# A change to a kernel

A Trainium2 kernel in Tile. Each change is traced through the code before it is run; then its result is given, and at the end why.

## The inputs

From the reference program:

~~~python
D_MODEL = 1024
BATCH = 1
SEQ = 512
DEPTH = 2
GRID_W = 64
CTX_LEN = 256
HEAD_DIM = 128
A_HEADS = 4
A_KV_HEADS = 2
B_HEADS = 4
B_KV_HEADS = 2
Q_WIDTH = (A_HEADS + B_HEADS) * HEAD_DIM
KV_WIDTH = 2 * (A_KV_HEADS + B_KV_HEADS) * HEAD_DIM
BLOCK = 128
WINDOW = 128
ROPE_THETA = 10000.0
FNET_GROUPS = 4
D_FF = 2816
CONV_W = 3
N_MOD = 6
N_ATTN_LAYERS = (DEPTH + 1) // 2
N_FOURIER_LAYERS = DEPTH // 2
EPS = 1e-6
kernel_name = "hybrid_dit_attn_fnet_convffn"
F32 = jnp.float32
_drawn_inputs = setup_inputs
def setup_inputs(seed: int = 0) -> dict:
    key = jax.random.key(seed)
    ks = jax.random.split(key, 17)
    def nrm(k, shape, scale):
        return jax.random.normal(k, shape, F32) * scale
    return {
        "x": nrm(ks[0], (BATCH, SEQ, D_MODEL), 1.0),
        "c": nrm(ks[1], (BATCH, D_MODEL), 1.0),
        "ctx": nrm(ks[2], (BATCH, CTX_LEN, D_MODEL), 1.0),
        "c_ctx": nrm(ks[3], (D_MODEL,), 1.0),
        "mod_w": nrm(ks[4], (DEPTH, D_MODEL, N_MOD * D_MODEL), 0.5 * D_MODEL ** -0.5),
        "mod_b": nrm(ks[5], (DEPTH, N_MOD * D_MODEL), 0.02),
        "norm_g": 1.0 + nrm(ks[6], (DEPTH, 4, D_MODEL), 0.02),
        "attn_w_in": nrm(ks[7], (N_ATTN_LAYERS, D_MODEL, Q_WIDTH + KV_WIDTH), D_MODEL ** -0.5),
        "attn_w_out": nrm(ks[8], (N_ATTN_LAYERS, Q_WIDTH, D_MODEL), Q_WIDTH ** -0.5),
        "q_norm_g": 1.0 + nrm(ks[9], (N_ATTN_LAYERS, HEAD_DIM), 0.02),
        "k_norm_g": 1.0 + nrm(ks[10], (N_ATTN_LAYERS, HEAD_DIM), 0.02),
        "sink": nrm(ks[11], (N_ATTN_LAYERS, B_HEADS), 0.5),
        "fourier_w_out": nrm(ks[12], (N_FOURIER_LAYERS, D_MODEL, D_MODEL), D_MODEL ** -0.5),
        "ffn_w_up": nrm(ks[13], (DEPTH, D_MODEL, 2 * D_FF), D_MODEL ** -0.5),
        "ffn_conv_w": nrm(ks[14], (DEPTH, CONV_W, 2 * D_FF), CONV_W ** -0.5),
        "ffn_conv_b": nrm(ks[15], (DEPTH, 2 * D_FF), 0.02),
        "ffn_w_down": nrm(ks[16], (DEPTH, D_FF, D_MODEL), D_FF ** -0.5),
    }
def setup_inputs(seed=0):
    import zlib
    import numpy as np
    out = dict(_drawn_inputs(seed))
    spreads = {}
    factors = {'norm_g': 3.229, 'q_norm_g': 8.0, 'k_norm_g': 8.0, 'sink': 64.0, 'ffn_conv_b': 5.395}
    for name, (base, spread) in spreads.items():
        noise = np.random.default_rng([zlib.crc32(name.encode()), seed]).standard_normal(out[name].shape)
        drawn = base * np.exp(spread * noise) if base else spread * noise
        out[name] = __import__('jax').numpy.asarray(drawn.astype(out[name].dtype))
    for name, factor in factors.items():
        out[name] = (out[name] * factor).astype(out[name].dtype)
    return out
~~~

## The kernel

This version passes the check below. Parts that the changes do not touch are left out, as marked.

~~~python
import math
from contextlib import ExitStack, contextmanager
import numpy as np
import concourse.bass as bass
import concourse.tile as tile
from concourse import mybir
from concourse._compat import with_exitstack
F32 = mybir.dt.float32
F32R = mybir.dt.float32r
BF16 = mybir.dt.bfloat16
I32 = mybir.dt.int32
AF = mybir.ActivationFunctionType
ALU = mybir.AluOpType
AX = mybir.AxisListType
PSUM = bass.MemoryType.PSUM
P = 128
D = 1024
KC = D // P
T = 512
TT = T // P
HT = T // 2
TC = 256
NK = TC + T
DFF = 2816
NF = DFF // P
GROUPS = [(0, 8), (8, 6), (14, 8)]
FIRST = 3
SUMS = [5, 7]
SEVEN = [(5, 6, 8, 10, 12, 14, 15, 17, 18, 20), (8, 9, 11, 12, 14, 15, 17, 18, 20)]
NSKEW = [6, 5]
EPS = 1e-6
SCALE = P ** -0.5
NEG = -1e30
SK = 4
SW = 1
SWEEP = [3, 6]
EARLY_D = 7
GP = [1, 1]
BP = [4, 1]
WARM = 22
HOT = [5, 3]
HOT2 = [2, 2, 2]
START = ("M0 W0 X0 M1 B0 W1 F00 X1 F10 M2 W2 M3 F01 F11 F20 W3 F21 M4 R2 F30 F31 F02 W4 F12 F22 F32 M5 W5 F40 "
         "F41 M6 F42 W6 F50 F52 W7 F60 M7 F62 F51 F61 F70 F71 F72")
FILL = [[1, 0, 1, 2, 3, 2, 1, 2],
# ... lines 46 to 52 left out
C_C, C_CC, C_MB, C_NG, C_CW, C_CB = 0, 8, 16, 112, 176, 440
C_SINK, C_ALL = 528, 532
K_ID, K_SEL, K_QD, K_ALL = 0, 128, 256, 260
@with_exitstack
def kernel_body(ctx: ExitStack, tc: tile.TileContext, a):
    nc = tc.nc
    V, S, G, PE, SY = nc.vector, nc.scalar, nc.gpsimd, nc.tensor, nc.sync
    cnt = [0]
    nbufs = {}
    def mk(pool, shape, dt=F32, tag=None, bufs=1):
        cnt[0] += 1
        n = nbufs.setdefault((id(pool), tag), (pool, bufs))[1]
        return pool.tile(shape, dt, tag=tag, name=f"{tag}_{cnt[0]}", bufs=n)
    @contextmanager
    def later(n):
        p = tc.cur_priority
        tc.cur_priority = p + n
        yield
        tc.cur_priority = p
    def f(ap):
        return ap.bitcast(F32)
    def mm3(out, ah, al, bh, bl, start, stop, skip=False):
        i = PE.matmul(out, lhsT=ah, rhs=bh, start=start, stop=False, skip_group_check=skip)
        PE.matmul(out, lhsT=ah, rhs=bl, start=False, stop=False, skip_group_check=skip)
        return i, PE.matmul(out, lhsT=al, rhs=bh, start=False, stop=stop, skip_group_check=skip)
    def follow(i, j):
        tc.add_manual_dep(i.ins, j.ins.name, mybir.DependencyInfo(
            mybir.DependencyClass.NoSync, mybir.DependencyReason.DATA), reason="order")
    fences = {}
    def fence():
        fences.clear()
        for i in nc.cur_bb.bb.instructions:
            fences[i.engine] = i.name
    def held(i):
        if i.ins.engine in fences:
            tc.add_manual_dep(i.ins, fences[i.ins.engine], mybir.DependencyInfo(
                mybir.DependencyClass.NoSync, mybir.DependencyReason.DATA), reason="fence")
    def split(h, l, src, eng=V):
        i = S.copy(out=h, in_=src), eng.tensor_tensor(out=l, in0=src, in1=f(h), op=ALU.subtract)
        for j in i:
            held(j)
    cp = ctx.enter_context(tc.tile_pool(name="cp", bufs=1))
    wp = ctx.enter_context(tc.tile_pool(name="wp", bufs=1))
    def raw(shape, src):
        t = mk(wp, shape, F32, "raw", 3)
        SY.dma_start(out=t, in_=src)
        return t
    def wpair(shape):
        return mk(wp, shape, F32R, "wh", 5), mk(wp, shape, F32R, "wl", 5)
# ... lines 102 to 105 left out
    yT = mk(cp, [P, KC, T], F32, "yT")
# ... lines 107 to 116 left out
    def ng(l, i):
        return cols[:, C_NG + (l * 4 + i) * KC:C_NG + (l * 4 + i + 1) * KC]
    def newton(y, v, t):
        V.tensor_tensor(out=t, in0=y, in1=y, op=ALU.mult)
        V.scalar_tensor_tensor(out=t, in0=t, scalar=-0.5, in1=v, op0=ALU.mult, op1=ALU.mult)
        V.scalar_tensor_tensor(out=y, in0=t, scalar=1.5, in1=y, op0=ALU.add, op1=ALU.mult)
    def rsqrt(y, v, t):
        V.tensor_scalar(out=t.bitcast(I32), in0=v.bitcast(I32), scalar1=1, scalar2=None, op0=ALU.logical_shift_right)
        V.tensor_scalar(out=y.bitcast(I32), in0=t.bitcast(I32), scalar1=-1.0, scalar2=float(0x5F3759DF),
                        op0=ALU.mult, op1=ALU.add)
        for _ in range(3):
            newton(y, v, t)
    W4 = HT // 4
    def busy(ps, src, n):
        for _ in range(n):
            PE.matmul(ps[:32, :src.shape[1]], lhsT=ones32, rhs=src, start=True, stop=True)
    def stat_add(ps, sq, n, first, last):
        w = n // 4
        for j in range(4):
            PE.matmul(ps[32 * j:32 * j + 32, :w], lhsT=ones32, rhs=sq[:, j * w:(j + 1) * w], start=first, stop=last)
    def rstd(ps):
        w = ps.shape[1]
        v, t, r = (mk(cp, [P, W4], F32, "st_" + c, 2)[:, :w] for c in "vtr")
        S.activation(out=r, in_=ps, func=AF.Abs_reciprocal_sqrt, bias=eps, scale=1.0 / D)
        V.tensor_scalar(out=v, in0=ps, scalar1=1.0 / D, scalar2=EPS, op0=ALU.mult, op1=ALU.add)
        V.tensor_tensor(out=t, in0=r, in1=r, op=ALU.mult)
        V.scalar_tensor_tensor(out=t, in0=t, scalar=-0.5, in1=v, op0=ALU.mult, op1=ALU.mult)
        V.scalar_tensor_tensor(out=v, in0=t, scalar=1.5, in1=r, op0=ALU.add, op1=ALU.mult)
        return v
    def stat_all(ps, sq, first, last):
        PE.matmul(ps[:, :HT], lhsT=ones32[:, :1].to_broadcast([P, P]), rhs=sq, start=first, stop=last)
    def rstd_all(ps):
        ps = ps[:, :HT]
        r, t, v = (mk(cp, [P, HT], F32, "md_t", 4) for _ in range(3))
        R = mk(cp, [P, HT], F32, "Rs", 3)
        S.activation(out=r, in_=ps, func=AF.Abs_reciprocal_sqrt, bias=eps, scale=1.0 / D)
        S.activation(out=v, in_=ps, func=AF.Identity, bias=eps, scale=1.0 / D)
        V.tensor_tensor(out=t, in0=r, in1=r, op=ALU.mult)
        V.scalar_tensor_tensor(out=t, in0=t, scalar=-0.5, in1=v, op0=ALU.mult, op1=ALU.mult)
        V.scalar_tensor_tensor(out=R, in0=t, scalar=1.5, in1=r, op0=ALU.add, op1=ALU.mult)
        return R
    def spread(r, pps, tag="misc"):
        Rs = mk(cp, [P, HT], F32, "Rs", 3)
        V.tensor_tensor(out=Rs.rearrange("p (j w) -> p j w", j=4), in0=r.unsqueeze(1).to_broadcast([P, 4, W4]),
                        in1=con[:, K_QD:K_QD + 4].unsqueeze(2).to_broadcast([P, 4, W4]), op=ALU.mult)
        R = mk(pps, [P, T], F32, tag, 2)
        PE.matmul(R[:, :HT], lhsT=con[:, K_SEL:K_SEL + P], rhs=Rs, start=True, stop=True)
        S.copy(out=Rs, in_=R[:, :HT])
        return Rs
    def stat_bcast(ps, pps, tag="misc"):
        return spread(rstd(ps[:, :W4]), pps, tag)
    def mod_tiles(items, R, kept=None):
        for i, (h, l, src, am, bm) in enumerate(items):
            t = mk(cp, [P, HT], F32, "md_t", 4) if kept is None else kept[i]
            if i % 2:
                G.tensor_tensor(out=t, in0=src, in1=R, op=ALU.mult)
                S.activation(out=t, in_=t, func=AF.Identity, bias=bm, scale=am)
                S.copy(out=h, in_=t)
                V.tensor_tensor(out=l, in0=t, in1=f(h), op=ALU.subtract)
            else:
                V.scalar_tensor_tensor(out=t, in0=src, scalar=am, in1=R, op0=ALU.mult, op1=ALU.mult)
                S.activation(out=h, in_=t, func=AF.Identity, bias=bm, scale=1.0)
                V.scalar_tensor_tensor(out=l, in0=t, scalar=bm, in1=f(h), op0=ALU.add, op1=ALU.subtract)
                if kept is not None:
                    with later(100):
                        S.activation(out=t, in_=t, func=AF.Identity, bias=bm, scale=1.0)
    halves = [slice(0, HT), slice(HT, T)]
    class YStat:
        def __init__(self, pool=None, direct=1):
            self.pool = pool
            self.direct = direct
            self.acc = None
            self.n = [0, 0]
            self.ps = {}
            self.last = {0: [], 1: []}
        def add(self, pps, src, hs):
            sl = slice(hs[0] * HT, (hs[-1] + 1) * HT)
            n = self.n[hs[0]]
            for h in hs:
                self.n[h] += 1
            if self.acc is None:
                self.acc = (mk(self.pool, [P, T], F32, "acc") if self.pool else mk(cp, [P, D], F32, "gacc"))[:, :T]
            if n == 0:
                S.activation(out=self.acc[:, sl], in_=src, func=AF.Square)
                return
            if not (self.direct > 1 and n == KC - 1 and hs == [1]):
                self.sq = mk(cp, [P, T], F32, "sq", 2)
            sq = self.sq
            S.activation(out=sq[:, sl], in_=src, func=AF.Square)
            if n < KC - self.direct:
                G.tensor_tensor(out=self.acc[:, sl], in0=self.acc[:, sl], in1=sq[:, sl], op=ALU.add)
                return
            for h in hs:
                self.last[h].append(sq)
        def sums_all(self, pps, h):
            ps = mk(pps, [P, T], F32, "misc", 2)
            stat_all(ps, self.acc[:, halves[h]], True, False)
            stat_all(ps, self.last[h][0][:, halves[h]], False, True)
            return ps
        def sums(self, pps, h):
            for i, sqs in self.last.items():
                if sqs:
                    self.ps[i] = mk(pps, [P, T], F32, "misc", 2)
                    stat_add(self.ps[i], self.acc[:, halves[i]], HT, True, False)
                for sq in sqs:
                    stat_add(self.ps[i], sq[:, halves[i]], HT, False, sq is sqs[-1])
            self.last = {0: [], 1: []}
            return self.ps[h]
    def x_update(h, l, gi, R, k, eng=None):
        hs = halves[h]
        t = mk(cp, [P, HT], F32, "md_t", 4)
        m = V.scalar_tensor_tensor(out=t, in0=yT[:, k, hs], scalar=der[:, l, gi, k:k + 1], in1=R, op0=ALU.mult,
                               op1=ALU.mult)
        return m, (eng or (G if k % 2 else V)).tensor_tensor(out=xT[:, k, hs], in0=xT[:, k, hs], in1=t, op=ALU.add)
    def remod(h, am, bm, R, ks=range(KC)):
        hs = halves[h]
        mod_tiles([(hh[:, k, hs], hl[:, k, hs], xT[:, k, hs], am[:, k:k + 1], bm[:, k:k + 1]) for k in ks], R,
                  [yT[:, k, hs] for k in ks])
    def boundary(ys, h, l, gi, pps, nxt=None, out=None):
        hs = halves[h]
        R = stat_bcast(ys.sums(pps, h), pps)
        ps = mk(pps, [P, T], F32, "misc", 2) if nxt else None
        for k in range(KC):
            x_update(h, l, gi, R, k)
            if nxt:
                sq = mk(cp, [P, T], F32, "sq", 2)
                S.activation(out=sq[:, :HT], in_=xT[:, k, hs], func=AF.Square)
                stat_add(ps, sq, HT, k == 0, k == KC - 1)
            elif k % 2:
                SY.dma_start(out=out[:, k - 1:k + 1, hs], in_=xT[:, k - 1:k + 1, hs])
            if k % 2:
                yield
        if nxt:
            R = stat_bcast(ps, pps)
            for k in range(0, KC, 2):
                remod(h, *nxt, R, (k, k + 1))
                yield
    class Plain:
        def __init__(self):
            self.acc = yT[:, 0, :]
            self.last = yT[:, KC - 1, :]
        def tiles(self, ys, h, l, gi, pps, am, urgent=False):
            hs = halves[h]
            ps = ys.sums(pps, h)
            if urgent:
                warm = mk(pps, [P, T], F32, "mm", 6)
                for s, n in zip(halves, HOT2):
                    busy(warm, ys.sq[:, s], n)
            R = stat_bcast(ps, pps)
            if urgent:
                busy(warm, R, HOT2[2])
            yield
            for k in range(KC):
                i = x_update(h, l, gi, R, k)
                if urgent and k == 1:
                    follow(i[0], j)
                j = i[1]
                x = xT[:, k, hs]
                S.activation(out=hh[:, k, hs], in_=x, func=AF.Copy, scale=am[:, k:k + 1])
                V.scalar_tensor_tensor(out=hl[:, k, hs], in0=x, scalar=am[:, k:k + 1], in1=f(hh[:, k, hs]),
                                       op0=ALU.mult, op1=ALU.subtract)
                sq = self.acc[:, hs] if k == 0 else self.last[:, hs] if k == KC - 1 else mk(cp, [P, T], F32, "sq", 2)[
                    :, :HT]
                S.activation(out=sq, in_=x, func=AF.Square)
                if 0 < k < KC - 1:
                    G.tensor_tensor(out=self.acc[:, hs], in0=self.acc[:, hs], in1=sq, op=ALU.add)
                if k % 2:
                    yield
        def columns(self, h, pps):
            ps = mk(pps, [P, T], F32, "misc", 2)
            for i in range(2):
                t = 2 * h + i
                for n, s in enumerate((self.acc, self.last)):
                    PE.matmul(ps[:, 2 * i:2 * i + 2], lhsT=s[:, t * P:(t + 1) * P], rhs=ones32[:, :2], start=n == 0,
                              stop=n == 1)
            return rstd(ps[:, :4])
        def rows(self, h, pps):
            ps = mk(pps, [P, T], F32, "misc", 2)
            stat_add(ps, self.acc[:, halves[h]], HT, True, False)
            stat_add(ps, self.last[:, halves[h]], HT, False, True)
            return rstd(ps[:, :W4])
    def derive(l, v):
        if v in (1, 4):
            V.scalar_tensor_tensor(out=der[:, l, v // 2, :], in0=mods[:, l, v, :], scalar=1.0, in1=ng(l, v // 2),
                                   op0=ALU.add, op1=ALU.mult)
        elif v in (2, 5):
            n = v // 2 + (v == 5)
            V.tensor_tensor(out=der[:, l, n, :], in0=mods[:, l, v, :], in1=ng(l, n), op=ALU.mult)
    def gemv_jobs(jobs, pps):
        for l, v in jobs:
            acc = mk(cp, [P, D], F32, "gacc", 1)
            for kk in range(4):
                w = raw([P, 2, D], a["mod_r"][v, kk])
                for i in range(2):
                    k = 2 * kk + i
                    if k == 0:
                        held(V.tensor_scalar(out=acc, in0=w[:, i, :], scalar1=scol[:, 0, k:k + 1], scalar2=None,
                                             op0=ALU.mult))
                    else:
                        held(V.scalar_tensor_tensor(out=acc, in0=w[:, i, :], scalar=scol[:, 0, k:k + 1], in1=acc,
                                                    op0=ALU.mult, op1=ALU.add))
                yield
            ps = mk(pps, [P, T], F32, "misc", 2)
            for j in range(4):
                PE.matmul(ps[32 * j:32 * j + 32, :256], lhsT=ones32, rhs=acc[:, j * 256:(j + 1) * 256], start=True,
                          stop=True)
            rs = mk(cp, [P, T], F32, "sq", 2)
            S.copy(out=rs[:, :256], in_=ps[:, :256])
            tp = mk(pps, [P, T], F32, "misc", 2)
            for b in range(2):
                PE.transpose(out=tp[:, b * P:(b + 1) * P], in_=rs[:, b * P:(b + 1) * P], identity=ident)
            mo = C_MB + l * 48 + v * KC
            V.tensor_tensor(out=mods[:, l, v, :].rearrange("p (j b) -> p j b", b=2),
                            in0=tp[:, :256].rearrange("p (b j r) -> p j b r", b=2, r=32)[:, :, :, 0],
                            in1=cols[:, mo:mo + KC].rearrange("p (j b) -> p j b", b=2), op=ALU.add)
            derive(l, v)
            yield
    def gemv_pe(pps):
        for j in range(2):
            ps = mk(pps, [P, T], F32, "gm", 1)
            for k in range(KC):
                w = raw([P, 2048], a["mod_p"][j, k])
                for q in range(4):
                    PE.matmul(ps[32 * q:32 * q + 32, :], lhsT=spad[:, k, :], rhs=w[:, q * T:(q + 1) * T],
                              start=k == 0, stop=k == KC - 1)
                yield
            rs = mk(cp, [P, T], F32, "sq", 2)
            S.copy(out=rs, in_=ps)
            tp = mk(pps, [P, T], F32, "gm", 1)
            for b in range(4):
                PE.transpose(out=tp[:, b * P:(b + 1) * P], in_=rs[:, b * P:(b + 1) * P], identity=ident)
            V.tensor_tensor(out=mods[:, 0, 2 * j + 2:2 * j + 4, :].rearrange("p v k -> p (v k)").rearrange(
                                "p (j b) -> p j b", b=4),
                            in0=tp.rearrange("p (b j r) -> p j b r", b=4, r=32)[:, :, :, 0],
                            in1=cols[:, C_MB + 16 * j + 16:C_MB + 16 * j + 32].rearrange("p (j b) -> p j b", b=4),
                            op=ALU.add)
            for v in (2 * j + 2, 2 * j + 3):
                derive(0, v)
            yield
    def pump(it, n=1):
        for _ in range(n):
            next(it, None)
    def out_weights(u, xp):
        r = raw([P, KC, 256], a["w_out"][u])
        ws = []
        for i in range(2):
            wh, wl = (xp.pair if u >= 2 else wpair)([P, KC, P])
            split(wh, wl, r[:, :, i * P:(i + 1) * P])
            ws.append([(wh[:, k, :], wl[:, k, :]) for k in range(KC)])
        return ws
    with ExitStack() as es:
        ap = es.enter_context(tc.tile_pool(name="ap", bufs=1, reuse_waits="tile"))
        Q = yT.rearrange("p a b -> p (a b)").rearrange("p (t d) -> p t d", d=D)
        K = mk(ap, [P, 6, T], F32, "K")
# ... lines 371 to 380 left out
        def keys(kv, parts):
            b0 = 0
            for pt, n in parts:
                for b in range(n):
                    PE.transpose(out=pt[:, b * P:(b + 1) * P], in_=K[:, b0 + b, kv * P:(kv + 1) * P], identity=ident)
                split(kh[:, b0 * P:(b0 + n) * P], kl[:, b0 * P:(b0 + n) * P], pt[:, :n * P])
                b0 += n
        def values(kv):
            vh, vl = wpair([P, 6, P])
            split(vh, vl, Vv[:, :, kv * P:(kv + 1) * P])
            return vh, vl
        with ExitStack() as e1:
            pj = e1.enter_context(tc.tile_pool(name="pj", bufs=1, reuse_waits="tile"))
            pps = e1.enter_context(tc.tile_pool(name="pps", bufs=1, space=PSUM, reuse_waits="tile"))
# ... lines 395 to 399 left out
            def load_mod(c):
                if c == KC - 1:
                    for i in range(2):
                        SY.dma_start(out=tails[i], in_=a["mod_s"][c, :, 4 * i:4 * i + 4, :])
                    return
                if hold[c] is None:
                    hold[c] = raw([P, KC, 256], a["mod_s"][c])
                else:
                    SY.dma_start(out=hold[c], in_=a["mod_s"][c])
            kva = {}
            def load_kva(c):
                kva[c] = raw([P, 2, T], a["w_kva"][c])
            def load_x(o):
                for k in range(0, KC, 4):
                    SY.dma_start(out=xT[:, k:k + 4, halves[o]], in_=a["xT"][:, o, k:k + 4, :])
# ... lines 415 to 440 left out
            def mod_tile(c, mid=None):
# ... lines 442 to 458 left out
                V.tensor_scalar(out=derc[:, c, :], in0=md[:, 1, :], scalar1=1.0, scalar2=ng(0, 0)[:, c:c + 1],
                                op0=ALU.add, op1=ALU.mult)
            def x_sums(src, n, eng=V, hot=0, ps=None, ks=range(KC)):
                if ps is None:
                    ps = mk(pps, [P, T], F32, "mm", 6)
                for k in ks:
                    sq = mk(pj, [P, HT], F32, "sqx", 6)
                    if k % 2:
                        eng.tensor_tensor(out=sq[:, :n], in0=src[:, k, :], in1=src[:, k, :], op=ALU.mult)
                    else:
                        S.activation(out=sq[:, :n], in_=src[:, k, :], func=AF.Square)
                    stat_add(ps, sq, n, k == 0, k == KC - 1)
                busy(warm, sq[:, :n], hot)
                return ps
# ... lines 473 to 491 left out
            def weights(c):
                if c % 2 == 0:
                    kw[c // 2] = wpair([P, 2, T])
                wh, wl = kw[c // 2]
                split(wh[:, c % 2, :], wl[:, c % 2, :], kva[c // 2][:, c % 2, :], G)
            ps0 = x_sums(xT[:, :, halves[0]], HT, V, HOT[0])
            def sums(i):
                ks = range(4 * i, 4 * i + 4)
                Rs[1] = x_sums(xT[:, :, halves[1]], HT, ps=Rs.get(1), ks=ks)
            def bcast(i, ps):
                Rs[i] = stat_bcast(ps, pps)
# ... lines 503 to 549 left out
            def k_out(dst, src, t0, is_ctx):
                if is_ctx:
                    S.copy(out=dst, in_=src)
                else:
                    roped(dst, src, t0, None)
# ... lines 555 to 575 left out
            def group_weights(g):
                r = raw([P, KC, 256], a["w_in"][g])
                out = []
                for i in range(2):
                    wh, wl = wpair([P, 4, 256])
                    split(wh, wl, r[:, 4 * i:4 * i + 4, :])
                    out.append((wh, wl))
                return out
            def project(ps, ws, sh, sl, t0):
                for i in range(2):
                    tk = slice((t0 + i) * P, (t0 + i + 1) * P)
                    for k in range(KC):
                        wh, wl = ws[k // 4]
                        mm3(ps[:, i, :], sh[:, k, tk], sl[:, k, tk], wh[:, k % 4, :], wl[:, k % 4, :], k == 0,
                            k == KC - 1)
                        if k % 2:
                            yield
# ... lines 593 to 624 left out
            def queries(pps, ws):
                for qi in range(1, 4):
                    ws = ws or group_weights(qi + 2)
                    for t0 in (0, 2):
                        ps = mk(pps, [P, 2, 256], F32, "gm", 1)
                        yield from project(ps, ws, hh, hl, t0)
                        q_out(qi, t0, ps)
                    ws = None
        with ExitStack() as e2:
            at = e2.enter_context(tc.tile_pool(name="at", bufs=1, reuse_waits="tile"))
            aps = e2.enter_context(tc.tile_pool(name="aps", bufs=1, space=PSUM, reuse_waits="tile"))
# ... lines 636 to 638 left out
            def out_first(pps, w):
# ... lines 640 to 647 left out
                for d in range(3):
                    n = ps[d].shape[1]
                    S.copy(out=yT[:, d, :n], in_=ps[d])
                    ys.add(pps, yT[:, d, :n], [0, 1] if d < 2 else [0])
            def kept(head):
                return Q[:, :, head * P:(head + 1) * P], [v[:, head, :].rearrange("p (t d) -> p t d", d=P)
                                                          for v in (hh, hl)]
# ... lines 655 to 690 left out
            def queries_t(head):
                qh = mk(at, [P, T], F32R, "qh", 1)
                ql = mk(at, [P, T], F32R, "ql", 1)
                pt = mk(aps, [P, T], F32, "PT", 2)
                for j in range(TT):
                    PE.transpose(out=pt[:, j * P:(j + 1) * P], in_=Q[:, j, head * P:(head + 1) * P],
                                 identity=ident)
                split(qh, ql, pt)
                return qh, ql
# ... lines 700 to 781 left out
    fx = ctx.enter_context(tc.tile_pool(name="fx", bufs=1, reuse_waits="tile"))
    pps = ctx.enter_context(tc.tile_pool(name="fps", bufs=1, space=PSUM, reuse_waits="tile"))
    n0 = (der[:, 0, 2, :], mods[:, 0, 3, :])
    n1 = (der[:, 1, 0, :], mods[:, 1, 0, :])
    n2 = (der[:, 1, 2, :], mods[:, 1, 3, :])
    def y_mm(pps, wts, movs, hs, last=True, ps=None):
        n = len(wts) - 1
        if ps is None:
            ps = mk(pps, [P, T], F32, "mm", 6)
            first = 0
        else:
            first = n
        sl = slice(hs[0] * HT, (hs[-1] + 1) * HT)
        for i in range(first, n + last):
            (wh, wl), (bh, bl) = wts[i], movs[i]
            mm3(ps[:, sl], wh, wl, bh[:, sl], bl[:, sl], i == 0, i == n)
        return ps, sl
    class Pairs:
        def __init__(self, es):
            self.first = es.enter_context(tc.tile_pool(name="x0", bufs=1, reuse_waits="tile"))
        def rest(self, es):
            self.pool = es.enter_context(tc.tile_pool(name="xp", bufs=1, reuse_waits="tile"))
            return self
        def pair(self, shape):
            return mk(self.first, shape, F32R, "xh", 4), mk(self.first, shape, F32R, "xl", 4)
        def spare(self, shape):
            return mk(self.pool, shape, F32R, "zh", 4), mk(self.pool, shape, F32R, "zl", 4)
    def up_weights(l, pairs, fis, eng=V):
        for fi in fis:
            r = raw([P, 2, KC, P], a["w_up"][l, fi])
            for i in range(2):
                wh, wl = pairs([P, KC, P])
                split(wh, wl, r[:, i, :, :], eng)
                yield [(wh[:, k, :], wl[:, k, :]) for k in range(KC)]
    KH = KC // 2
    def blocks_of(v):
        return [[v[:, c * KH:(c + 1) * KH, h] for h in halves] for c in range(2)]
    def seven_inputs(xp):
        (b11, b12), (b21, b22) = blocks_of(yT)
        hi, lo = blocks_of(hh), blocks_of(hl)
# ... lines 822 to 830 left out
        return b
    def seven_weights(l, fi):
        r = raw([P, 2, KC, P], a["w_up"][l, fi])
        s = mk(wp, [P, 4, KH, P], F32, "raw", 3)
# ... lines 835 to 846 left out
        return w
    def seven_products(l, fi, pps, bs):
        w = seven_weights(l, fi)
        x, y = (mk(pps, [P, T], F32, "mm", 6) for _ in range(2))
        xs, ys = (mk(cp, [P, T], F32, "sq", 2) for _ in range(2))
        begun = {}
        def product(n, ps, h):
            (wh, wl), (bh, bl) = w[n], bs[n]
            new = id(ps) not in begun
            m = []
            for k in range(KH):
                m += mm3(ps[:, halves[h]], wh[:, k, :], wl[:, k, :], bh[:, k, :], bl[:, k, :], new and k == 0,
                         k == KH - 1, True)
            if new:
                begun[id(ps)] = m[-1]
            else:
                follow(m[0], begun[id(ps)])
# ... lines 864 to 872 left out
        V.tensor_tensor(out=x, in0=x, in1=xs, op=ALU.add)
        product("7", y, 1)
        S.copy(out=ys[:, :HT], in_=y[:, HT:])
        V.tensor_tensor(out=y, in0=y, in1=ys, op=ALU.add)
        return x, y
    def out_proj(xp, ys, ws):
        O = [(hh[:, k, :], hl[:, k, :]) for k in range(KC)]
        def part(d, hs):
            ps, sl = y_mm(pps, ws[d], O, hs)
            S.copy(out=yT[:, d, sl], in_=ps[:, sl])
            ys.add(pps, yT[:, d, sl], hs)
        skew = range(2, KC)
        for u in range(1, 4):
            if u > 1:
                ws += out_weights(u, xp)
            for d in range(max(3, 2 * u), 2 * u + 2):
                part(d, [0])
        rest = boundary(ys, 0, 0, 1, pps, n0)
        pump(rest, BP[0])
        for d in skew:
            part(d, [1])
            if d >= SK:
                pump(rest, BP[1])
        pump(rest, 100)
        return ys
    def ffn(l, xp, ready, pre, mid, gem, plain=None):
        ys = YStat()
        skew = NSKEW[l]
        H = [(hh[:, k, :], hl[:, k, :]) for k in range(KC)]
        def up_mm(ps, w, sl):
            for k, ((wh, wl), (bh, bl)) in enumerate(zip(w, H)):
                mm3(ps[:, sl], wh, wl, bh[:, sl], bl[:, sl], k == 0, k == KC - 1)
        def conv(fi, i, ps, fix=None, neg=False):
            ci = fi + NF * i
            wc = [cols[:, C_CW + (l * 3 + t) * 44 + ci:C_CW + (l * 3 + t) * 44 + ci + 1] for t in range(3)]
            if neg:
                wc = [ncw[:, t, fi:fi + 1] for t in range(3)]
            bc = cols[:, C_CB + l * 44 + ci:C_CB + l * 44 + ci + 1]
            cv = mk(xp.pool, [P, T], F32, "cv%d" % i, 2)
            if fix is not None:
                R, bc, e0, e1 = fix
                p, ps = ps, mk(cp, [P, T], F32, "sq", 2)
                for h in range(2):
                    V.tensor_tensor(out=ps[:, halves[h]], in0=p[:, halves[h]], in1=R[h], op=ALU.mult)
            S.activation(out=cv, in_=ps, func=AF.Identity, bias=bc, scale=wc[1])
            V.scalar_tensor_tensor(out=cv[:, 1:], in0=ps[:, :T - 1], scalar=wc[0], in1=cv[:, 1:],
                                   op0=ALU.mult, op1=ALU.add)
            V.scalar_tensor_tensor(out=cv[:, :T - 1], in0=ps[:, 1:], scalar=wc[2], in1=cv[:, :T - 1],
                                   op0=ALU.mult, op1=ALU.add)
            if fix is not None:
                for c, e in ((0, e0), (T - 1, e1)):
                    V.tensor_tensor(out=cv[:, c:c + 1], in0=cv[:, c:c + 1], in1=e, op=ALU.subtract)
            return cv
        gs = {}
        def gated(fi, cg, cv, f0):
            S.activation(out=cg, in_=cg, func=AF.Silu)
            V.tensor_tensor(out=cv, in0=cg, in1=cv, op=ALU.mult)
            if (fi - f0) % 2 == 0:
                gs["t"] = xp.pair([P, 2, T])
            gh, gl = (t[:, (fi - f0) % 2, :] for t in gs["t"])
            split(gh, gl, cv)
            gs[fi] = (gh, gl)
        first = []
        def begin(us):
            for u in us:
                fi, i = divmod(u, 2)
                if u >= len(ready):
                    ready.extend(up_weights(l, xp.pair if u >= 4 else wpair, [fi]))
                first.append((fi, i, ready[u], mk(pps, [P, T], F32, "mm", 6)))
        def sweep(us, sl, ks=range(KC)):
            for k in ks:
                bh, bl = H[k]
                for u in us:
                    w, ps = first[u][2:]
                    mm3(ps[:, sl], w[k][0], w[k][1], bh[:, sl], bl[:, sl], k == 0, k == KC - 1)
        if plain is None:
            begin(range(skew))
            sweep(range(skew), halves[0], range(SW))
            pre()
            fence()
            sweep(range(skew), halves[0], range(SW, KC))
            sweep([0], halves[1])
        else:
            ha = slice(0, HT + 2)
            ub = mk(fx, [P, 4, 2, 3], F32, "ub")
            V.memset(ub[:, 0, :, :], 0.0)
            for us in (range(4), range(4, skew)):
                begin(us)
                if us[-1] == skew - 1:
                    begin([skew])
                sweep(us, ha)
                for u in us:
                    S.copy(out=ub[:, 0, u % 2, u // 2:u // 2 + 1], in_=first[u][3][:, HT:HT + 1])
            pre()
            taps = [cols[:, C_CW + (l * 3 + t) * 44:C_CW + (l * 3 + t + 1) * 44].rearrange(
                "p (i f) -> p i f", i=2)[:, :, :3] for t in range(3)]
            V.tensor_tensor(out=ub[:, 1, :, :], in0=ub[:, 0, :, :], in1=taps[0], op=ALU.mult)
            V.tensor_tensor(out=ub[:, 2, :, :], in0=ub[:, 0, :, :], in1=taps[2], op=ALU.mult)
            V.tensor_tensor(out=ub[:, 3, :, :], in0=ub[:, 0, :, :], in1=taps[1], op=ALU.mult)
            for t in (1, 2):
                V.tensor_tensor(out=ub[:, 3, :, :], in0=ub[:, 3, :, :], in1=ub[:, t, :, :], op=ALU.add)
            V.tensor_tensor(out=ub[:, 3, :, :], in0=ub[:, 3, :, :], in1=cols[:, C_CB + l * 44:C_CB + (l + 1) * 44]
                            .rearrange("p (i f) -> p i f", i=2)[:, :, :3], op=ALU.add)
            R = [plain.rows(0, pps), None]
            sweep(range(skew), halves[1], range(SWEEP[0]))
            R[0] = spread(R[0], pps)
            fence()
            remod(0, *n2, R[0])
            R[1] = plain.rows(1, pps)
            sweep(range(skew), halves[1], range(*SWEEP))
            R[1] = spread(R[1], pps)
            sweep(range(skew), halves[1], range(SWEEP[1], KC))
            remod(1, *n2, R[1])
        cg = None
        for u, (fi, i, w, ps) in enumerate(first):
            if u == skew:
                for s in halves:
                    up_mm(ps, w, s)
            elif plain is None and u:
                up_mm(ps, w, halves[1])
            c = conv(fi, i, ps, (R, *(ub[:, n, i, fi:fi + 1] for n in (3, 1, 2))) if u < skew and plain else None)
            if i == 0:
                cg = c
            else:
                gated(fi, cg, c, 0)
        ncw = mk(cp, [P, 3, NF], F32, "ncw")
        V.tensor_scalar(out=ncw, in0=cols[:, C_CW + l * 132:C_CW + (l + 1) * 132].rearrange("p (t f) -> p t f", t=3)[
            :, :, NF:], scalar1=-1.0, scalar2=None, op0=ALU.mult)
        for gi, (f0, nch) in enumerate(GROUPS):
            end = gi == len(GROUPS) - 1
            for fi in range(max(f0, FIRST), f0 + nch):
                if fi == SUMS[l]:
                    bs = seven_inputs(xp)
                if fi in SEVEN[l]:
                    cc = [conv(fi, i, u, None, i == 1) for i, u in enumerate(seven_products(l, fi, pps, bs))]
                else:
                    cc = []
                    for i, w in enumerate(up_weights(l, wpair, [fi])):
                        ps = mk(pps, [P, T], F32, "mm", 6)
                        up_mm(ps, w, slice(0, T))
                        cc.append(conv(fi, i, ps))
                gated(fi, cc[0], cc[1], f0)
                if l == 0 and fi not in SEVEN[l]:
                    pump(gem, GP[0])
            g_ = [gs[fi] for fi in range(f0, f0 + nch)]
            ws = {}
            def part(d, hs, ps=None):
                ps, sl = y_mm(pps, ws[d], g_, hs, True, ps)
                if gi == 0:
                    S.copy(out=yT[:, d, sl], in_=ps[:, sl])
                else:
                    V.tensor_tensor(out=yT[:, d, sl], in0=yT[:, d, sl], in1=ps[:, sl], op=ALU.add)
                if end:
                    ys.add(pps, yT[:, d, sl], hs)
            def weights(d):
                r = raw([P, nch, P], a["w_down%d" % gi][l, d])
                wh, wl = (xp.spare if end and 4 <= d < 7 else wpair)([P, nch, P])
                split(wh, wl, r)
                ws[d] = [(wh[:, c, :], wl[:, c, :]) for c in range(nch)]
            hs = {d: [0, 1] if not end or d == 0 else [0] for d in range(KC)}
            begun = {}
            if end:
                fence()
            keep = dict(fences)
            fences.clear()
            for d in range(2):
                weights(d)
            fences.update(keep)
            for d in range(2):
                begun[d] = y_mm(pps, ws[d], g_, hs[d], False)[0]
            for d in range(KC):
                if d not in ws:
                    weights(d)
                part(d, hs[d], begun.get(d))
                if gem is not None and not end:
                    pump(gem, GP[1])
            if end:
                mid(ys)
                for d in range(1, KC):
                    part(d, [1])
        return ys
    with ExitStack() as es:
        xp = Pairs(es).rest(es)
        ys = out_proj(xp, ys, ow)
        plain = Plain()
        ys = ffn(0, xp, [], lambda: pump(boundary(ys, 1, 0, 1, pps, n0), 100),
                 lambda y: pump(plain.tiles(y, 0, 0, 3, pps, n1[0]), 6),
                 gemv_jobs([(1, v) for v in range(5)], pps))
    with ExitStack() as es:
        up = es.enter_context(tc.tile_pool(name="up", bufs=1, reuse_waits="tile", side="right"))
        M1 = 258
        A = [mk(up, [P, 4, M1], F32R, "A%d" % i) for i in range(2)]
        B = [mk(up, [P, 4, 256], F32R, "B%d" % i) for i in range(2)]
        N = [mk(up, [4, M1], F32R, "N%d" % i) for i in range(2)]
        wk = es.enter_context(tc.tile_pool(name="wk", bufs=1, reuse_waits="tile", side="right"))
        zs = ExitStack()
        zp = zs.enter_context(tc.tile_pool(name="zp", bufs=1, reuse_waits="tile"))
# ... lines 1070 to 1075 left out
        Z = [mk(zp, [P, TT, 4, 256], F32R, "Z%d" % i) for i in range(2)]
        def over_channels(g, h):
            ps = mk(pps, [P, 2, 256], F32, *(("misc", 2) if h else ("mm", 6)))
            m = {}
            for i in range(2):
                ts_ = slice((2 * h + i) * P, (2 * h + i + 1) * P)
                for c in range(2):
                    k = 2 * g + c
                    m[i, c] = mm3(ps[:, i, :], hh[:, k, ts_], hl[:, k, ts_], ft[0][:, c, :], ft[1][:, c, :],
                                  i + c == 0, i + c == 2)
            for c in range(2):
                follow(m[1, c][c], m[0, c][c])
            if h:
                split(Z[0][:, 2:4, g, :], Z[1][:, 2:4, g, :], ps)
                return
            for t in range(2):
                rc = r0[:, 2 * t:2 * t + 1]
                held(S.activation(out=Z[0][:, t, g, :], in_=ps[:, t, :], func=AF.Copy, scale=rc))
                held(V.scalar_tensor_tensor(out=Z[1][:, t, g, :], in0=ps[:, t, :], scalar=rc,
                                            in1=f(Z[0][:, t, g, :]), op0=ALU.mult, op1=ALU.subtract))
        def tables(h, r=None):
            if h == 0:
                for (th, tl), src in ((ct, lc), (st, ls)):
                    split(th[:, 0:2, :], tl[:, 0:2, :], src[:, 0:2, :], G)
                return
            for i in range(2):
                t = 2 * h + i
                rc = r[:, 2 * i:2 * i + 1]
                for (th, tl), src in ((ct, lc), (st, ls)):
                    S.activation(out=th[:, t, :], in_=src[:, t, :], func=AF.Copy, scale=rc)
                    V.scalar_tensor_tensor(out=tl[:, t, :], in0=src[:, t, :], scalar=rc, in1=f(th[:, t, :]),
                                           op0=ALU.mult, op1=ALU.subtract)
# ... lines 1108 to 1121 left out
        sums, ends = {}, {}
        def over_tokens(key, i, lhs, tab, ts, last=True):
            n = tab[0].shape[2]
            m = lhs[0].shape[2]
            if key not in sums:
                sums[key] = mk(pps, [P, T], F32, "mm", 6)
            ps = sums[key][:m, i * n:(i + 1) * n]
            for t in ts:
                m3 = mm3(ps, lhs[0][:, t, :], lhs[1][:, t, :], tab[0][:, t, :], tab[1][:, t, :], t == 0 and i == 0,
                    t == TT - 1 and last)
                if t in (0, TT - 1):
                    if i:
# ... lines 1134 to 1136 left out
        def cosines(key, dst, lhs, ts, b):
            ps = over_tokens(key, 0, lhs, ct, ts)
            if ts[-1] == TT - 1:
                V.tensor_tensor(out=ps[:, 0:1], in0=ps[:, 0:1], in1=b, op=ALU.add)
                split(dst[0], dst[1], ps)
        def group(g, ts):
            cosines(g, [v[:, g, :] for v in A], [z[:, :, g, 0:P] for z in Z], ts, fb[:, g:g + 1])
            ps = over_tokens((g // 2,), g % 2, [z[:, :, g, P:] for z in Z], st, ts, g % 2 == 1)
            if ts[-1] == TT - 1 and g % 2:
                split(B[0][:, g - 1:g + 1, :], B[1][:, g - 1:g + 1, :],
                      sums[g // 2,].rearrange("p (a b) -> p a b", a=2))
        def fourier_weights(d, eng=G):
            r = raw([P, 4, 2, P], a["w_f"][d])
            pm = (yT[:, 6:8, :] if d in (1, 3, 5) else mk(cp, [P, 2, T], F32, "gacc")).rearrange(
                "p a (g c) -> p a g c", g=4)
            held(eng.tensor_tensor(out=pm[:, 0, :, :], in0=r[:, :, 0, :], in1=r[:, :, 1, :], op=ALU.add))
            held(V.tensor_tensor(out=pm[:, 1, :, :], in0=r[:, :, 1, :], in1=r[:, :, 0, :], op=ALU.subtract))
            wh, wl = wpair([P, 2, 4, P])
            split(wh, wl, pm)
            return wh, wl
        r0 = plain.columns(0, pps)
        fb = shift()
        tables(0)
        nyh, nyl = wpair([4, D])
        split(nyh, nyl, raw([4, D], a["w_ny"]))
        rest = plain.tiles(ys, 1, 0, 3, pps, n1[0])
        pump(rest)
        over_channels(0, 0)
        fence()
        over_channels(3, 0)
        pump(rest)
        over_channels(1, 0)
        over_channels(2, 0)
        group(0, [0, 1])
        group(1, [0, 1])
        group(2, [0, 1])
        pump(rest)
        over_channels(1, 1)
        over_channels(0, 1)
        pump(rest)
        pump(rest)
        over_channels(2, 1)
        r1 = plain.columns(1, pps)
        group(3, [0, 1])
        over_channels(3, 1)
# ... lines 1182 to 1189 left out
        zs.close()
        xp = Pairs(ctx)
        early = []
        ys = YStat(wk, 2)
        for d in range(KC):
            wh, wl = w_f.pop() if w_f else fourier_weights(d)
            pq = mk(pps, [P, T], F32, "mm", 6)
            for g in range(4):
                mm3(pq[:, :256], wh[:, 1, g, :], wl[:, 1, g, :], B[0][:, g, :], B[1][:, g, :], g == 0, g == 3)
            pp = mk(pps, [P, T], F32, "mm", 6)
            mm3(pp[:, :M1], nyh[:, d * P:(d + 1) * P], nyl[:, d * P:(d + 1) * P], N[0], N[1], True, False)
            for g in range(4):
                mm3(pp[:, :M1], wh[:, 0, g, :], wl[:, 0, g, :], A[0][:, g, :], A[1][:, g, :], False, g == 3)
            qs = mk(wk, [P, 256], F32, "qs", 2)
            S.copy(out=qs, in_=pq[:, :256])
            V.tensor_tensor(out=yT[:, d, 0:256], in0=pp[:, 0:256], in1=qs, op=ALU.add)
            if d == KC - 1:
                ys.add(pps, yT[:, d, halves[0]], [0])
            S.copy(out=yT[:, d, 256:257], in_=pp[:, 256:257])
            V.tensor_tensor(out=yT[:, d, 511:256:-1], in0=pp[:, 1:256], in1=qs[:, 1:256], op=ALU.subtract)
            if d == KC - 1:
                ys.add(pps, yT[:, d, halves[1]], [1])
            else:
                ys.add(pps, yT[:, d, :], [0, 1])
            if d == EARLY_D:
                early += up_weights(1, xp.pair, [0])
        split(hh[:, :, HT:HT + 2], hl[:, :, HT:HT + 2], n2[1].unsqueeze(2).to_broadcast([P, KC, 2]))
    with ExitStack() as es:
        xp.rest(es)
        y1 = ys
        rest = plain.tiles(y1, 0, 1, 1, pps, n2[0], True)
        pump(rest)
        early += up_weights(1, wpair, [1], G)
        pump(rest, 5)
        fence()
        ys = ffn(1, xp, early, lambda: pump(plain.tiles(y1, 1, 1, 1, pps, n2[0]), 6),
                 lambda y: pump(boundary(y, 0, 1, 3, pps, None, a["out"]), 100), gemv_jobs([(1, 5)], pps), plain)
        hb = halves[1]
        for k in range(KC):
            S.activation(out=yT[:, k, hb], in_=yT[:, k, hb], func=AF.Copy, scale=der[:, 1, 3, k:k + 1])
        R = rstd_all(ys.sums_all(pps, 1))
        for k in range(0, KC, 2):
            t = mk(cp, [P, T], F32, "sq", 2).rearrange("p (a b) -> p a b", a=2)
            V.tensor_tensor(out=t, in0=yT[:, k:k + 2, hb], in1=R.unsqueeze(1).to_broadcast([P, 2, HT]), op=ALU.mult)
            for i, eng in enumerate((V, G)):
                eng.tensor_tensor(out=xT[:, k + i, hb], in0=xT[:, k + i, hb], in1=t[:, i, :], op=ALU.add)
            SY.dma_start(out=a["out"][:, k:k + 2, hb], in_=xT[:, k:k + 2, hb])
def _constants():
# ... lines 1238 to 1264 left out
def _layout(i):
    def colv(v):
        return np.asarray(v).reshape(-1, P).T
# ... lines 1268 to 1272 left out
    def chan(v):
        return v.T.reshape(KC, P, -1).transpose(1, 0, 2)
    w_in = i["attn_w_in"][0]
    hp = np.concatenate([perm, P + perm])
    def rows(cidx):
        return w_in[:, cidx].reshape(KC, P, -1)
    kva = rows(np.concatenate([1024 + hp, 1280 + np.arange(256)])).reshape(4, 2, P, T).transpose(0, 2, 1, 3)
# ... lines 1280 to 1299 left out
def kernel(**inputs):
# ... lines 1301 to 1306 left out
    for n, v in arrays.items():
        a[n[3:]] = nc.dram_tensor(n, v.shape, mybir.dt.from_np(v.dtype), kind="ExternalInput").ap()
    a["out"] = nc.dram_tensor("out_xT", (P, KC, T), F32, kind="ExternalOutput").ap()
# ... lines 1310 to 1315 left out
~~~

## The check

Each version is built for the chip and then run in the instruction-level simulator with its race detector on. The run must end, and the outputs must be finite and agree with the reference within bounds. A version can fail by a data race, a semaphore race, a deadlock, NaN or inf, wrong values, a read of memory that it has not written, or a refusal by the build. The simulator fills memory that was never written with NaN and refuses most reads of bytes that still belong to an earlier tile. Tile gives a tile its slot at its first write; tiles of one tag take their slots in the order in which the code first writes them, while other ready work may be reordered; a deadlock over slots is found when the kernel is built. The race detector takes semaphore waits and drains, with what follows from them, as order. Queue order serves between TensorE's matmuls and transposes, except in the row-tile case below; on another engine it does not order a compute instruction's write after an earlier compute instruction's read, whatever the distance. It also counts as data races, when nothing orders them, two engines on one PSUM bank and 32-partition quadrant, reads included; two matmuls from different row tiles of one tiling mode into one bank and quadrant; and two Pool instructions in which different Q7 cores both read or both write the same 16 partitions, the cores being counted from each operand's start partition. A wait on an engine's compute instruction covers its earlier compute instructions. Most reads of SBUF or PSUM bytes last written under another tensor's name are refused, padding included.

## Change 1, to the kernel above

~~~diff
--- before.py
+++ after.py
@@ -165,10 +165,10 @@
         return Rs
     def stat_bcast(ps, pps, tag="misc"):
         return spread(rstd(ps[:, :W4]), pps, tag)
-    def mod_tiles(items, R, kept=None):
+    def mod_tiles(items, R, kept=None, eng=None):
         for i, (h, l, src, am, bm) in enumerate(items):
             t = mk(cp, [P, HT], F32, "md_t", 4) if kept is None else kept[i]
-            if i % 2:
+            if i % 2 and eng is not V:
                 G.tensor_tensor(out=t, in0=src, in1=R, op=ALU.mult)
                 S.activation(out=t, in_=t, func=AF.Identity, bias=bm, scale=am)
                 S.copy(out=h, in_=t)
@@ -228,10 +228,10 @@
         m = V.scalar_tensor_tensor(out=t, in0=yT[:, k, hs], scalar=der[:, l, gi, k:k + 1], in1=R, op0=ALU.mult,
                                op1=ALU.mult)
         return m, (eng or (G if k % 2 else V)).tensor_tensor(out=xT[:, k, hs], in0=xT[:, k, hs], in1=t, op=ALU.add)
-    def remod(h, am, bm, R, ks=range(KC)):
+    def remod(h, am, bm, R, ks=range(KC), eng=None):
         hs = halves[h]
         mod_tiles([(hh[:, k, hs], hl[:, k, hs], xT[:, k, hs], am[:, k:k + 1], bm[:, k:k + 1]) for k in ks], R,
-                  [yT[:, k, hs] for k in ks])
+                  [yT[:, k, hs] for k in ks], eng)
     def boundary(ys, h, l, gi, pps, nxt=None, out=None):
         hs = halves[h]
         R = stat_bcast(ys.sums(pps, h), pps)
@@ -255,7 +255,7 @@
         def __init__(self):
             self.acc = yT[:, 0, :]
             self.last = yT[:, KC - 1, :]
-        def tiles(self, ys, h, l, gi, pps, am, urgent=False):
+        def tiles(self, ys, h, l, gi, pps, am, urgent=False, eng=None, pe=False):
             hs = halves[h]
             ps = ys.sums(pps, h)
             if urgent:
@@ -265,9 +265,11 @@
             R = stat_bcast(ps, pps)
             if urgent:
                 busy(warm, R, HOT2[2])
+            if pe and h == 0:
+                self.ps = mk(pps, [P, T], F32, "mm", 6)
             yield
             for k in range(KC):
-                i = x_update(h, l, gi, R, k)
+                i = x_update(h, l, gi, R, k, eng)
                 if urgent and k == 1:
                     follow(i[0], j)
                 j = i[1]
@@ -275,10 +277,12 @@
                 S.activation(out=hh[:, k, hs], in_=x, func=AF.Copy, scale=am[:, k:k + 1])
                 V.scalar_tensor_tensor(out=hl[:, k, hs], in0=x, scalar=am[:, k:k + 1], in1=f(hh[:, k, hs]),
                                        op0=ALU.mult, op1=ALU.subtract)
-                sq = self.acc[:, hs] if k == 0 else self.last[:, hs] if k == KC - 1 else mk(cp, [P, T], F32, "sq", 2)[
-                    :, :HT]
+                sq = mk(cp, [P, T], F32, "sq", 2)[:, :HT] if pe or 0 < k < KC - 1 else (self.last if k else self.acc)[
+                    :, hs]
                 S.activation(out=sq, in_=x, func=AF.Square)
-                if 0 < k < KC - 1:
+                if pe:
+                    stat_add(self.ps[:, h * W4:], sq, HT, k == 0, k == KC - 1)
+                elif 0 < k < KC - 1:
                     G.tensor_tensor(out=self.acc[:, hs], in0=self.acc[:, hs], in1=sq, op=ALU.add)
                 if k % 2:
                     yield
@@ -290,11 +294,8 @@
                     PE.matmul(ps[:, 2 * i:2 * i + 2], lhsT=s[:, t * P:(t + 1) * P], rhs=ones32[:, :2], start=n == 0,
                               stop=n == 1)
             return rstd(ps[:, :4])
-        def rows(self, h, pps):
-            ps = mk(pps, [P, T], F32, "misc", 2)
-            stat_add(ps, self.acc[:, halves[h]], HT, True, False)
-            stat_add(ps, self.last[:, halves[h]], HT, False, True)
-            return rstd(ps[:, :W4])
+        def rows(self, h):
+            return rstd(self.ps[:, h * W4:(h + 1) * W4])
     def derive(l, v):
         if v in (1, 4):
             V.scalar_tensor_tensor(out=der[:, l, v // 2, :], in0=mods[:, l, v, :], scalar=1.0, in1=ng(l, v // 2),
@@ -320,8 +321,9 @@
             for j in range(4):
                 PE.matmul(ps[32 * j:32 * j + 32, :256], lhsT=ones32, rhs=acc[:, j * 256:(j + 1) * 256], start=True,
                           stop=True)
-            rs = mk(cp, [P, T], F32, "sq", 2)
+            rs = acc
             S.copy(out=rs[:, :256], in_=ps[:, :256])
+            yield
             tp = mk(pps, [P, T], F32, "misc", 2)
             for b in range(2):
                 PE.transpose(out=tp[:, b * P:(b + 1) * P], in_=rs[:, b * P:(b + 1) * P], identity=ident)
@@ -938,7 +940,7 @@
                 fi, i = divmod(u, 2)
                 if u >= len(ready):
                     ready.extend(up_weights(l, xp.pair if u >= 4 else wpair, [fi]))
-                first.append((fi, i, ready[u], mk(pps, [P, T], F32, "mm", 6)))
+                first.append((fi, i, ready[u], mk(pps, [P, T], F32, "mm", 6) if plain is None or u < skew else None))
         def sweep(us, sl, ks=range(KC)):
             for k in ks:
                 bh, bl = H[k]
@@ -973,16 +975,17 @@
                 V.tensor_tensor(out=ub[:, 3, :, :], in0=ub[:, 3, :, :], in1=ub[:, t, :, :], op=ALU.add)
             V.tensor_tensor(out=ub[:, 3, :, :], in0=ub[:, 3, :, :], in1=cols[:, C_CB + l * 44:C_CB + (l + 1) * 44]
                             .rearrange("p (i f) -> p i f", i=2)[:, :, :3], op=ALU.add)
-            R = [plain.rows(0, pps), None]
+            R = [plain.rows(0), None]
             sweep(range(skew), halves[1], range(SWEEP[0]))
             R[0] = spread(R[0], pps)
             fence()
-            remod(0, *n2, R[0])
-            R[1] = plain.rows(1, pps)
+            remod(0, *n2, R[0], eng=V)
+            R[1] = plain.rows(1)
             sweep(range(skew), halves[1], range(*SWEEP))
             R[1] = spread(R[1], pps)
             sweep(range(skew), halves[1], range(SWEEP[1], KC))
-            remod(1, *n2, R[1])
+            remod(1, *n2, R[1], eng=V)
+            first[skew] = first[skew][:3] + (mk(pps, [P, T], F32, "mm", 6),)
         cg = None
         for u, (fi, i, w, ps) in enumerate(first):
             if u == skew:
@@ -1159,7 +1162,7 @@
         tables(0)
         nyh, nyl = wpair([4, D])
         split(nyh, nyl, raw([4, D], a["w_ny"]))
-        rest = plain.tiles(ys, 1, 0, 3, pps, n1[0])
+        rest = plain.tiles(ys, 1, 0, 3, pps, n1[0], False, V)
         pump(rest)
         over_channels(0, 0)
         fence()
@@ -1217,12 +1220,12 @@
     with ExitStack() as es:
         xp.rest(es)
         y1 = ys
-        rest = plain.tiles(y1, 0, 1, 1, pps, n2[0], True)
+        rest = plain.tiles(y1, 0, 1, 1, pps, n2[0], True, V, True)
         pump(rest)
         early += up_weights(1, wpair, [1], G)
         pump(rest, 5)
         fence()
-        ys = ffn(1, xp, early, lambda: pump(plain.tiles(y1, 1, 1, 1, pps, n2[0]), 6),
+        ys = ffn(1, xp, early, lambda: pump(plain.tiles(y1, 1, 1, 1, pps, n2[0], False, V, True), 6),
                  lambda y: pump(boundary(y, 0, 1, 3, pps, None, a["out"]), 100), gemv_jobs([(1, 5)], pps), plain)
         hb = halves[1]
         for k in range(KC):
~~~

### Trace

1. The diff in order.
 - `mod_tiles`/`remod` gain `eng`; with `eng is V` odd items take the V path. Touches `yT` (kept), `hh`, `hl`.
 - `Plain.tiles` gains `eng` and `pe`. With `pe` and `h == 0` it makes `self.ps`, tag "mm" (6 slots).
 - `x_update(..., eng)`: the `xT` add may go to V.
 - With `pe`, every square goes to an "sq" tile and `stat_add` sums it at `self.ps[:, h * W4:]`.
 - `rows` loses its "misc" tile and its `yT` operands, and reads 64 columns of `self.ps`.
 - `gemv_jobs`: `rs = acc` replaces an "sq" tile, and a `yield` is added after the copy.
 - `begin`: in the `plain` case the unit at `skew` gets no PSUM tile; `first[skew]` gets it after both `remod` calls.
 - Calls: `eng=V` on `tiles` for layer 0 half 1; `V, True` for both layer 1 halves.

2. `mod_tiles` with V. Does an odd item still write everything? `if i % 2 and eng is not V` is false, so t = src·am·R on V, h = t + bm on S, l = (t + bm) − h on V, and the `later(100)` activation adds bm to t in `yT`. On the G path t already held the bias when h was copied, so the same values arrive in h, l and kept t. Operands are SBUF tiles from partition 0. The in-place activation of t follows the reads of t by Tile's tracking, so this closes.

3. `x_update` on V: `xT[:, k, hs]` and t are both SBUF and start in quadrant 0, so the quadrant rule of the Trainium skill for VectorE is met. Tile orders the read after write between the two V instructions. Closed.

4. PSUM for `self.ps`. `w = n // 4 = 64`; half 0 uses columns 0..63 and half 1 columns 64..127 of one bank, quadrant j for slice j. Does half 1's `start` at k = 0 damage half 0? The Trainium skill's PSUM page says that a first matmul clears bits, not data, over the bank and its quadrants. Half 0's last addition is at k = 7, inside `pump(rest, 5)`: trips 2 to 5 of the generator cover k = 0..7, all before `pre()` starts half 1. No later half 0 matmul meets the cleared bits, so both sums survive. `rows(0)` reads after half 1's matmuls in program order, and Tile orders accesses by bank. All matmuls use K = 128, so no second row tile takes part.

5. "mm" slots. Is there a cycle over six? First writes run: `warm`, `self.ps`, units 0..3, unit 4, then unit 5. Unit 4 is the seventh and needs `warm`'s release, which follows `busy(warm, R, HOT2[2])`, issued before it. Unit 5 is first written in the conv loop at `u == skew`, after `rows(1)` has finished with `self.ps`. With `skew = NSKEW[1] = 5`, the `None` in `first[5]` is not touched by `sweep(us, ha)`, by the `ub` copies or by `sweep(range(skew), ...)`, and `first[skew] = first[skew][:3] + (...)` fills it before the loop. `ready` has four entries from `early`, then two more at u = 4, so `ready[5]` exists. No cycle here.

6. "sq": with `pe`, eight tiles a half, each written by S and read by four matmuls, then free. `columns` and the non-`pe` layer 0 calls still write `acc` at k = 0 and `last` at k = 7: `(self.last if k else self.acc)`. Closed.

7. `rs = acc`: the copy writes `acc[:, :256]` while the j = 0 matmul reads it. The copy reads `ps[:, :256]` over all quadrants, so it waits for all four matmuls, which read all of `acc`. Values hold.

8. The added `yield`. How many trips does a job take, and how many pumps exist? Before: four in the `kk` loop plus one after `derive`, five a job. Now: four, one after `S.copy`, one after `derive`: six. Layer 0 is given `gemv_jobs([(1, v) for v in range(5)], pps)`, which now needs 30 pumps instead of 25.
 Pumps in `ffn(0, ...)`: `if l == 0 and fi not in SEVEN[l]: pump(gem, GP[0])` with `GP = [1, 1]`. The fi loop runs 3..7, 8..13, 14..21. Taking away `SEVEN[0]` = 5, 6, 8, 10, 12, 14, 15, 17, 18, 20 leaves 3, 4, 7, 9, 11, 13, 16, 19, 21: nine.
 `if gem is not None and not end: pump(gem, GP[1])` runs for d = 0..7 in groups 0 and 1: sixteen. The sum is 25, which the old count matched exactly.
 With six trips, job v = 0 ends at pump 6, v = 1 at 12, v = 2 at 18, v = 3 at 24. Pump 25 does `kk = 0` of v = 4 and stops. The generator is made in the call's argument list and no other name holds it, and `ffn` is printed whole, so nothing drains it.

9. What does v = 4 of layer 1 write? `mods[:, 1, 4, :]` and, through `derive` with `v in (1, 4)`, `der[:, 1, 2, :]`. Other printed writers: `gemv_pe` writes layer 0 only (`derive(0, v)`); the layer 1 call makes `gemv_jobs([(1, 5)], pps)`, which writes `der[:, 1, 3, :]`. So no printed line writes `der[:, 1, 2, :]`.
 Readers: `n2 = (der[:, 1, 2, :], mods[:, 1, 3, :])`. `plain.tiles(y1, 0, 1, 1, pps, n2[0], True, V, True)` uses `am[:, k:k + 1]` as the scale of `S.activation(out=hh[:, k, hs], ...)` and as the scalar of the `hl` instruction; `remod(0, *n2, ...)` reads it again. The allocation of `der` stands in left-out lines, and a fill there is not assumed.

10. The layer 1 job has 16 pumps (d = 0..7 in groups 0 and 1) for six trips, so `der[:, 1, 3, :]` is written in time. The unfinished v = 4 job leaves `gacc` written by one V instruction with no later accessor, so its slot is freed and `YStat`'s own "gacc" tile can take it.

11. Weighing. The lost job is a matter of Python trip counts, the same on every schedule, while the PSUM and slot changes close. The read in step 9 is of bytes that nothing wrote, and the NaN in `hh` would only follow from that read. Forecast: the run is expected to fail on the read of never-written `der[:, 1, 2, :]`, with NaN as the nearest other label.

Verdict before the run: it reads memory that it has not written, or goes out of bounds (chance of passing: 4 in 100).

### Result

The version read memory that it had not written, or went out of bounds.

~~~text
RuntimeError: Attempt to read data for sbuf tensor der_10_73 (id: 15) accessed memory that's uninitialized
~~~

## Trying a fix

Step 8 found it and step 9 names the tile: `der_10_73` is `der`, whose `der[:, 1, 2, :]` the unfinished v = 4 job never writes. A repair must supply 30 pumps before the last group; raising `GP[0]` does so and keeps the added `yield`.

~~~diff
--- before.py
+++ after.py
@@ -36,5 +36,5 @@
 SWEEP = [3, 6]
 EARLY_D = 7
-GP = [1, 1]
+GP = [2, 1]
 BP = [4, 1]
 WARM = 22
~~~

Nine pumps of two and sixteen of one give 34 for 30 trips; the thirtieth falls at fi = 16, before `YStat` of layer 0 first writes its "gacc" tile. Layer 1 keeps sixteen for six. Two trips in a row take two "raw" tiles, each read by V before the next is needed, so a slot cycle is unlikely. The main risk is a fault in layer 1 that the stop hid, such as reading half 0 sums in `self.ps` after half 1's start. Chance of passing: 83 in 100.

The patched version passed the check.

The pass confirms that the raised `GP[0]` finishes every job in time; it was not run on a chip. It cures the fault and keeps the change whole; each of the nine pumps in the `fi` loop of layer 0 now asks for two trips instead of one. "30 pumps before the last group" is false: 28 come before it, the thirtieth inside it at fi = 16. At fi = 7, 11 and 16 the two trips take no "raw" tile. Raising `GP[1]` would also supply enough pumps (not run).

## Why change 1 failed

The deciding rule is Python's: each `next` runs a generator to its following `yield` and no further, so code behind the last pump is never issued and Tile has nothing to order. In the passing kernel the last pump ran the last `derive`, with no pump to spare.

By the code a chip would be harmed as well: no instruction stores the scale, so leftover bytes would scale `hh` and `hl` (not run).

The trace in hindsight. Step 8 decided it; its counts of nine, sixteen, 25 and 30 recompute, and step 9 names the slice and its readers. The message gives only the tile; the patch, which lets the v = 4 job finish, bears out the slice.

Two steps hold a false statement. Step 6 says that `columns` writes `acc` and `last`; it only reads them, as the `lhsT` of its matmuls, and the writes come from the non-`pe` calls of `tiles`, so its conclusion stands. Step 10 says the unfinished job "leaves `gacc` written by one V instruction"; `for i in range(2)` under `kk = 0` issues two, the `tensor_scalar` for k = 0 and the `scalar_tensor_tensor` for k = 1. The slot conclusion is unaffected.

Step 9 left open whether left-out lines fill `der`; the message settles that the bytes read were not written. The pass of the patched version bears out the conclusions of steps 4, 5 and 7: the sums in `self.ps`, the "mm" slots and `rs = acc` hold in the check.

To carry over. When a `yield` is added to or moved in a generator advanced by a fixed number of pumps, recount yields per job against the pumps on every call, and check that the code that stores each result still runs before that result is read.
